# A change to a kernel

A Trainium2 kernel in raw Bass. Each change is traced through the code before it is run; then its result is given, and at the end why.

## The inputs

From the reference program:

~~~python
D_MODEL = 1024
BATCH = 1
SEQ = 1024
DEPTH = 1
DEC_BATCH = 8
DEC_SEQ = 1
PAST_LEN = 1024
PAGE_SIZE = 128
GROUPS = ((128, 1), (512, 4), (2048, 16))
N_GROUPS = 3
HD_A = 64
H_G = D_MODEL // 256
A_QKV = N_GROUPS * 3 * H_G * HD_A
A_OUT = H_G * HD_A
Q_BLOCK = 128
ATTN_SCALE = HD_A ** -0.5
N_BUCKETS = 32
REL_MAX_DIST = 2048
HB = D_MODEL // 128
DK = 128
DV = 128
B_QK = HB * DK
B_V = HB * DV
CONV_W = 4
CONV_DIM = 2 * B_QK + B_V
CHUNK = 64
N_IN = A_QKV + CONV_DIM + B_V + 2 * HB + 2 * D_MODEL
SPLIT_IDX = [A_QKV, A_QKV + CONV_DIM, A_QKV + CONV_DIM + B_V, A_QKV + CONV_DIM + B_V + HB,
             A_QKV + CONV_DIM + B_V + 2 * HB, A_QKV + CONV_DIM + B_V + 2 * HB + D_MODEL]
D_FF = -(-8 * D_MODEL // (3 * 256)) * 256
EPS = 1e-6
kernel_name = "hybrid_dilated_attn_gated_deltanet_decode_step"
_drawn_inputs = setup_inputs
def setup_inputs(seed: int = 0) -> dict:
    key = jax.random.key(seed)
    ks = jax.random.split(key, 22)
    f32 = jnp.float32
    nrm = lambda k, shape: jax.random.normal(k, shape, f32)
    lens = [min(w, PAST_LEN) for (w, _) in GROUPS]
    dt = jnp.exp(jax.random.uniform(ks[12], (DEPTH, HB), f32, math.log(1e-3), math.log(1e-1)))
    return {
        'x_prompt': nrm(ks[0], (BATCH, SEQ, D_MODEL)),
        'x_sample': nrm(ks[1], (DEC_BATCH, DEC_SEQ, D_MODEL)),
        'cache_kv_w128': nrm(ks[2], (DEPTH, DEC_BATCH, lens[0], 2, H_G, HD_A)),
        'cache_kv_w512': nrm(ks[3], (DEPTH, DEC_BATCH, lens[1], 2, H_G, HD_A)),
        'cache_kv_w2048': nrm(ks[4], (DEPTH, DEC_BATCH, lens[2], 2, H_G, HD_A)),
        'state_delta': 0.1 * nrm(ks[5], (DEPTH, DEC_BATCH, HB, DK, DV)),
        'state_conv': nrm(ks[6], (DEPTH, DEC_BATCH, CONV_W - 1, CONV_DIM)),
        'rel_bias': 0.5 * nrm(ks[7], (N_BUCKETS, N_GROUPS * H_G)),
        'norm_pre_mix': 1.0 + 0.02 * nrm(ks[8], (DEPTH, D_MODEL)),
        'w_in': nrm(ks[9], (DEPTH, D_MODEL, N_IN)) * D_MODEL ** -0.5,
        'conv_w': nrm(ks[10], (DEPTH, CONV_W, CONV_DIM)) * CONV_W ** -0.5,
        'a_log': jnp.log(jax.random.uniform(ks[11], (DEPTH, HB), f32, 1.0, 16.0)),
        'dt_bias': dt + jnp.log(-jnp.expm1(-dt)),
        'norm_delta': 1.0 + 0.02 * nrm(ks[13], (DEPTH, DV)),
        'w_branch_a': nrm(ks[14], (DEPTH, A_OUT, D_MODEL)) * A_OUT ** -0.5,
        'w_branch_b': nrm(ks[15], (DEPTH, B_V, D_MODEL)) * B_V ** -0.5,
        'w_out': nrm(ks[16], (DEPTH, D_MODEL, D_MODEL)) * D_MODEL ** -0.5,
        'norm_post_mix': 1.0 + 0.02 * nrm(ks[17], (DEPTH, D_MODEL)),
        'norm_pre_ffn': 1.0 + 0.02 * nrm(ks[18], (DEPTH, D_MODEL)),
        'w_ffn_in': nrm(ks[19], (DEPTH, D_MODEL, 2 * D_FF)) * D_MODEL ** -0.5,
        'w_ffn_out': nrm(ks[20], (DEPTH, D_FF, D_MODEL)) * D_FF ** -0.5,
        'norm_post_ffn': 1.0 + 0.02 * nrm(ks[21], (DEPTH, D_MODEL)),
    }
def setup_inputs(seed=0):
    import zlib
    import numpy as np
    out = dict(_drawn_inputs(seed))
    spreads = {}
    factors = {'norm_delta': 3.446, 'norm_post_mix': 3.485, 'norm_pre_ffn': 3.508, 'norm_post_ffn': 4.752}
    for name, (base, spread) in spreads.items():
        noise = np.random.default_rng([zlib.crc32(name.encode()), seed]).standard_normal(out[name].shape)
        drawn = base * np.exp(spread * noise) if base else spread * noise
        out[name] = __import__('jax').numpy.asarray(drawn.astype(out[name].dtype))
    for name, factor in factors.items():
        out[name] = (out[name] * factor).astype(out[name].dtype)
    return out
~~~

## The kernel

This version passes the check below. Parts that the changes do not touch are left out, as marked.

~~~python
import math
from contextlib import ExitStack
import concourse.bass as bass
from concourse import mybir
FP = mybir.dt.float32
FR = mybir.dt.float32r
ACT = mybir.ActivationFunctionType
ALU = mybir.AluOpType
AX = mybir.AxisListType
P = 128
D = 1024
L = 1024
NS = 8
NT = L // P
T = L + NS
KT = D // P
NG, HA, HD = 3, 4, 64
HB, DK = 8, 128
# ... lines 19 to 21 left out
FF = 2816
FT = FF // P
# ... lines 24 to 32 left out
    def __init__(self, sem, per=1, skip=0):
        self.sem, self.per, self.skip = sem, per, skip
    def at(self, turn, step=1):
        return turn * self.per + (step - self.skip)
class Filler:
# ... lines 38 to 45 left out
    def finish(self):
        self.upto(1 << 20)
def sums(per_slot):
    return [sum(per_slot[:p + 1]) for p in range(len(per_slot))]
def build(nc, a, o):
    ctx = ExitStack()
    with ctx:
        n_names = [0]
        def sb(stack, name, shape, dt=FP):
            return stack.enter_context(nc.sbuf_tensor(name, shape, dt))
        def pb(stack, name):
            return stack.enter_context(nc.psum_tensor(name, [P, 512], FP))
        live = []
        def sem(name):
            n_names[0] += 1
            live.append(nc.alloc_semaphore(name=f"{name}_{n_names[0]}"))
            return live[-1]
        def clear_semaphores():
            with nc.Block() as block:
                @block.gpsimd
                def _(pool):
                    for x in live:
                        pool.sem_clear(x)
# ... lines 69 to 73 left out
        def start(eng, amount, *sems):
            for x in sems:
                eng.sem_inc(x, amount)
        def dram(name, shape):
            return nc.dram_tensor(name, shape, FP, kind="Internal").ap()
        gate_scr = dram("gate_scr", (2, HB, P, T))
        ob_scr = dram("ob_scr", (HB, P, T))
        x1_scr = dram("x1_scr", (T, D))
        mix_scr = dram("mix_scr", (KT, P, T))
        act_scr = dram("act_scr", (FT, P, T))
        bias_scr = dram("bias_scr", (NG * HA, P, 3 * P))
        early = ExitStack()
        xT_hi = sb(early, "xT_hi", [P, KT, T], FR)
        xT_lo = sb(early, "xT_lo", [P, KT, T], FR)
        ident = sb(early, "ident", [P, P])
# ... lines 89 to 95 stand in the diff
                rows = [sb(s, f"rows{j}{tag}", [P, D]) for j in range(2)]
                normed = [sb(s, f"normed{j}{tag}", [P, D]) for j in range(2)]
                sq = sb(s, f"sq{tag}", [P, D])
                wrow = sb(s, f"wrow{tag}", [P, D])
                stat = sb(s, f"stat{tag}", [P, 2, 4])
                loaded = [ev("loaded"), ev("loaded")]
                const, squared = sem("const"), [ev("squared", 3, -1), ev("squared", 3, -1)]
                made = [ev("made", 1, -1), ev("made", 1, -1)]
                turned = [ev("turned", 2, -1), ev("turned", 2, -1)]
                hi_done = [ev("hi", 2), ev("hi", 2)]
                lo_done = [ev("lo", 2, -1), ev("lo", 2, -1)]
                eps = sem("eps")
                def tiles(eng, stage, finish):
                    def run(i, stage_next):
                        stage(eng, i, 1, P, i * 2 + 1)
                        finish(eng, i, 0, P, i * 2)
                        stage_next(i)
                        finish(eng, i, 1, P, i * 2 + 1)
                    stage(eng, 0, 0, P, 0)
                    with eng.Fori(0, NT // 2 - 1) as i:
                        run(i, lambda i: stage(eng, i + 1, 0, P, i * 2 + 2))
                    run(NT // 2 - 1, lambda i: stage(eng, NT // 2, 0, NS, NT))
                    finish(eng, NT // 2, 0, NS, NT)
                def nothing(*_):
                    pass
                def load(sp, i, j, n, t):
                    sp.wait_ge(made[j].sem, made[j].at(i, 0))
                    sp.dma_start(rows[j][:n], row_tile(t)).then_inc(loaded[j].sem, 16)
                def stats(act, i, j, n, t):
                    act.wait_ge(loaded[j].sem, i * 16 + 16)
# ... lines 126 to 132 left out
                    nc.scalar.activation(stat[:n, j, 1:2], stat[:n, j, 0:1], ACT.Ln, scale=1.0 / D,
                                         bias=stat[:n, 0, 3:4]).then_inc(squared[j].sem, 1)
                    act.wait_ge(squared[j].sem, squared[j].at(i, 2))
                    nc.scalar.activation(stat[:n, j, 2:3], stat[:n, j, 1:2], ACT.Exp,
                                         scale=-0.5).then_inc(squared[j].sem, 1)
                def split_hi(act, i, j, n, t):
                    for half in range(2):
                        act.wait_ge(turned[j].sem, turned[j].at(i, half + 1))
                        src = banks[2 * j + half][:].rearrange("p (k c) -> p k c", k=4)[:, :, :n]
                        nc.scalar.activation(
                            xT_hi[:, 4 * half:4 * half + 4, bass.ds(t * P, n)], src,
                            ACT.Copy).then_inc(hi_done[j].sem, 1)
                def center(v, i, j, n, t):
                    v.wait_ge(squared[j].sem, squared[j].at(i, 3))
                    v.wait_ge(turned[j].sem, turned[j].at(i, 0))
                    nc.vector.scalar_tensor_tensor(normed[j][:n], rows[j][:n], stat[:n, j, 2:3],
                                                   wrow[:n], ALU.mult, ALU.mult).then_inc(made[j].sem, 1)
                def split(v, i, j, n, t):
                    for half in range(2):
                        v.wait_ge(hi_done[j].sem, hi_done[j].at(i, half + 1))
                        src = banks[2 * j + half][:].rearrange("p (k c) -> p k c", k=4)[:, :, :n]
                        at = (slice(None), slice(4 * half, 4 * half + 4), bass.ds(t * P, n))
                        nc.vector.tensor_tensor(xT_lo[at], src, xT_hi[at].bitcast(FP),
                                                ALU.subtract).then_inc(lo_done[j].sem, 1)
                def turn(pe, i, j, n, t):
                    pe.wait_ge(made[j].sem, made[j].at(i))
                    for half in range(2):
                        pe.wait_ge(lo_done[j].sem, lo_done[j].at(i, half - 1) if half else lo_done[j].at(i, 0))
                        for k in range(4):
                            last = nc.tensor.transpose(banks[2 * j + half][:, k * P:k * P + n],
                                                       normed[j][:n, (4 * half + k) * P:(4 * half + k + 1) * P],
                                                       ident[:n, :n])
                        last.then_inc(turned[j].sem, 1)
                with nc.Block() as block:
                    @block.sync
                    def _(sp):
                        sp.dma_start(wrow[:], weight.partition_broadcast(P)).then_inc(const, 16)
                        sp.dma_start(ident[:], a["c_ident"]).then_inc(const, 16)
                        tiles(sp, load, nothing)
                    @block.vector
                    def _(v):
                        start(v, 1, *(e.sem for e in made + lo_done))
                        nc.vector.memset(stat[:, :, 3:4], EPS).then_inc(eps, 1)
                        v.wait_ge(const, 32)
                        tiles(v, center, split)
                    @block.scalar
                    def _(act):
                        nc.scalar.preload_act_table_set("natural_log_exp_and_others")
                        start(act, 1, *(e.sem for e in squared))
                        act.wait_ge(eps, 1)
                        tiles(act, stats, split_hi)
                    @block.tensor
                    def _(pe):
                        start(pe, 1, *(e.sem for e in turned))
                        pe.wait_ge(const, 32)
                        tiles(pe, nothing, turn)
        xs = a["x_sample"].rearrange("b s d -> (b s) d")
        xp = a["x_prompt"][0]
        norm_block(lambda t: xs if isinstance(t, int) and t == NT else xp[bass.ds(t * P, P)],
                   a["norm_pre_mix"][0])
        beta_all = sb(early, "beta_all", [P, HB, NT + 1])
        gcol = sb(early, "gcol", [P, HB, NT + 1])
        stage_g = sb(early, "stage_g", [P, 4, HB, NT])
# ... lines 196 to 201 stand in the diff
            return nc.vector.tensor_tensor(dst, src, hi.bitcast(FP), ALU.subtract)
        def passes(out, stat_hi, stat_lo, mov_hi, mov_lo, start, stop):
            nc.tensor.matmul(out, stat_lo, mov_hi, start=start, stop=False)
            nc.tensor.matmul(out, stat_hi, mov_lo, start=False, stop=False)
            return nc.tensor.matmul(out, stat_hi, mov_hi, start=False, stop=stop)
        w_in = a["w_in"][0].rearrange("(k p) n -> p k n", p=P)
        def beta_decay_steps(s):
            raw = sb(s, "ba_raw", [P, KT, 16]); hi = sb(s, "ba_hi", [P, KT, 16], FR)
            lo = sb(s, "ba_lo", [P, KT, 16], FR)
            ch = sb(s, "ba_ch", [16, T]); tok = sb(s, "ba_tok", [P, NT + 1, 16])
# ... lines 212 to 219 left out
            def load(sp):
                with nc.allow_non_contiguous_dma(reason="16 columns"):
                    sp.dma_start(raw[:], w_in[:, :, BA0:BA0 + 16]).then_inc(ld, 16)
# ... lines 223 to 225 left out
            def pe_first(pe):
                pe.wait_ge(sp_lo, 1)
                for g in range(3):
                    c = slice(g * G3, (g + 1) * G3)
                    for k in range(KT):
                        last = passes(banks[g][:16, :G3], hi[:, k], lo[:, k], xT_hi[:, k, c], xT_lo[:, k, c],
# ... lines 232 to 248 left out
            def act_first(act):
                act.wait_ge(ld, 64)
                split_weights_hi(act, hi[:], raw[:]).then_inc(sp_hi, 1)
                nc.scalar.activation(ea[:], par[:, 0], ACT.Exp).then_inc(ac, 1)
                for g in range(3):
                    act.wait_ge(pj, g + 1)
                    nc.scalar.activation(ch[:, g * G3:(g + 1) * G3], banks[g][:16, :G3], ACT.Copy).then_inc(evac, 1)
            def act_second(act):
# ... lines 257 to 265 left out
                nc.scalar.activation(eg_s[:].rearrange("p n h b -> p (n h b)"), banks[4][:, 2 * HB * NT:2 * HB * NT + 2 * HB * NS], ACT.Copy).then_inc(ac, 1)
                act.wait_ge(ac, 6)
                nc.scalar.activation(eg_s[:, 0], eg_s[:, 0], ACT.Exp).then_inc(ac, 1)
            def dve_first(v):
                v.wait_ge(sp_hi, 1)
                split_lo(v, lo[:], raw[:], hi[:]).then_inc(sp_lo, 1)
                nc.vector.memset(x[:], 0.0).then_inc(dv, 1)
            def dve_second(v):
# ... lines 274 to 280 left out
                nc.vector.tensor_tensor(x[:, HB:], x[:, HB:], par[:, 1].unsqueeze(2).to_broadcast([P, HB, NT + 1]),
                                        ALU.add).then_inc(tk, 1)
# ... lines 283 to 288 left out
                nc.vector.tensor_tensor(x[:], x[:], t[:], ALU.add).then_inc(dv, 1)
# ... lines 290 to 302 left out
                part = [banks[4][:, 64 * i:64 * i + 64].rearrange("p (h c) -> p h c", h=HB) for i in range(2)]
                nc.vector.tensor_copy(stage_g[:, 1], part[0]).then_inc(dv, 1)
                nc.vector.tensor_copy(gls[:], part[1]).then_inc(dv, 1)
                v.wait_ge(dv, 11)
                nc.vector.tensor_scalar(stage_g[:, 2], stage_g[:, 1], -0.5 * math.log(DK), None, ALU.add).then_inc(dv, 1)
                nc.vector.tensor_tensor(stage_g[:, 0], stage_g[:, 1], lnb[:, :, :NT], ALU.add)
                nc.vector.tensor_tensor(stage_g[:, 3], gls[:], stage_g[:, 1], ALU.subtract).then_inc(dv, 1)
# ... lines 310 to 318 left out
            def _(v):
                nc.vector.memset(ident_ones[:], 1.0).then_inc(ones_set, 1)
                v.wait_ge(ones_set, 1)
# ... lines 322 to 340 left out
        def bias_steps(s):
# ... lines 342 to 360 left out
            def copies(v):
                v.wait_ge(ld, 48)
                nc.vector.tensor_copy(wide[:], table[:].unsqueeze(2).to_broadcast([33, NG * HA, P])).then_inc(spread, 1)
                for n in range(NG * HA):
                    v.wait_ge(mm, n + 1)
                    nc.vector.tensor_copy(res[:, n], banks[n % 8][:, :3 * P]).then_inc(cp, 1)
# ... lines 367 to 371 left out
        def attention_block():
            with ExitStack() as s, nc.Block() as block:
                KV, Q = 2 * HA * HD, HA * HD
# ... lines 375 to 404 left out
                def blocks(g, t):
# ... lines 406 to 420 left out
                def _(sp):
# ... lines 422 to 434 left out
                    for g in range(NG):
# ... lines 436 to 440 left out
                        for t in range(NT + 1):
                            if t == NT:
                                wt(sp, "kv_ev", g, t + 1)
                                dst = o[("kv128_s", "kv512_s", "kv2048_s")[g]][0, :, 0].rearrange("b s h d -> b (s h d)")
# ... lines 445 to 466 left out
                def _(pe):
# ... lines 468 to 491 left out
                    def scores(g, t):
# ... lines 493 to 495 left out
                        for h in range(HA):
                            m, r = h // 2, 64 * (h % 2)
                            dst = banks[h % 2][:, m * 256 + 256 - P * len(ks):m * 256 + 256]
# ... lines 499 to 549 left out
                def _(act):
# ... lines 551 to 567 left out
                    def kv_steps(g):
                        for t in range(NT + 1):
# ... lines 570 to 574 left out
                            dst = kv2[g % 2][:, t] if t < NT else kv_s[:, g]
# ... lines 576 to 665 left out
        def merge_steps(s):
# ... lines 667 to 685 left out
            def merge(v):
# ... lines 687 to 708 left out
                def part(g):
# ... lines 710 to 736 left out
        def sample_attention_block():
            with ExitStack() as s, nc.Block() as block:
# ... lines 739 to 825 left out
                def _(sp):
                    sp.dma_start(table[:32], a["rel_bias"]).then_inc(const_ld, 16)
                    sp.dma_start(table[32:33], a["c_ones"][0:1, :NG * HA]).then_inc(const_ld, 16)
                    sp.dma_start(onehot[:], a["c_onehot_s"]).then_inc(const_ld, 16)
                    for g, (name, step) in enumerate((("cache_kv_w128", 1), ("cache_kv_w512", 4), ("cache_kv_w2048", 16))):
                        rows = a[name][0].rearrange("b r s h d -> r b (s h d)")[::step]
                        sp.dma_start(cache[g][:NKEY[g]], rows).then_inc(cache_ld[g], 16)
                    merge_load(sp)
                    with nc.allow_non_contiguous_dma(reason="96 scores change partitions"):
                        c.reached(sp, "self")
                        sp.dma_start(scr[:], self_[:]).then_inc(moved, 16)
                        sp.wait_ge(moved, 16)
                        for b in range(NS):
                            sp.dma_start(self_r[HA * b:HA * b + HA], scr[b].rearrange("g h -> h g")).then_inc(moved, 16)
                        sp.wait_ge(moved, 16 * 9)
                @block.tensor
                def _(pe):
# ... lines 843 to 873 left out
                    for m in range(2):
                        bank = banks[1 + m]
                        for g in range(NG):
                            nc.tensor.matmul(bank[:, :2 * NS], kv_s[:, g, 256 + m * P:256 + (m + 1) * P],
                                             pd[:, g, m].rearrange("p b e -> p (b e)"), start=(g == 0), stop=False,
                                             skip_group_check=True)
# ... lines 880 to 889 left out
                def _(act):
                    nc.scalar.preload_act_table_set("natural_log_exp_and_others")
                    c.reached(act, "max")
                    nc.scalar.activation(S[:], S[:], ACT.Exp, bias=st[:, 1:2], accum_out=st[:, 2:3]).then_inc(expd, 1)
                    merge_exps(act)
        def pair_block(name, turns, nk_a, rhs_a, rhs_b, w_a, w_b, gates, out_scr, prelude=None):
            nk = nk_a + KT
            with ExitStack() as s, nc.Block() as block:
                raw = [sb(s, f"{name}_raw{j}", [P, nk, P]) for j in range(2)]
                hi = [sb(s, f"{name}_hi{j}", [P, nk, P], FR) for j in range(2)]
                lo = [sb(s, f"{name}_lo{j}", [P, nk, P], FR) for j in range(2)]
# ... lines 901 to 904 left out
                loaded = [sem("p_loaded") for _ in range(2)]; gate_in = [sem("p_gates") for _ in range(2)]
                hi_done = [sem("p_hi") for _ in range(2)]; lo_done = [sem("p_lo") for _ in range(2)]
                group = [sem("p_group") for _ in range(2)]; tile_done = [sem("p_tile") for _ in range(2)]
                drained = [sem("p_drained") for _ in range(3)]
                joined = [sem("p_joined") for _ in range(2)]; stored = [sem("p_stored") for _ in range(2)]
                tanh_done, silu_done = sem("p_tanh"), sem("p_silu")
# ... lines 911 to 927 left out
                def _(sp):
                    with sp.Fori(0, turns // 2) as i:
                        for j in range(2):
                            n = 2 * i + j
                            sp.wait_ge(lo_done[j], 1 + i)
                            sp.dma_start(raw[j][:, :nk_a], w_a(n)).then_inc(loaded[j], 16)
                            sp.dma_start(raw[j][:, nk_a:], w_b(n)).then_inc(loaded[j], 16)
                            if gates:
                                sp.wait_ge(joined[j], 1 + i)
                                for g, dst in ((0, ta[j]), (1, tb[j])):
                                    sp.dma_start(dst[:], gate_scr[g, bass.ds(n, 1)].rearrange("o p t -> (o p) t")
                                                 ).then_inc(gate_in[j], 16)
                a_hi, a_lo = sem("p_a_hi"), sem("p_a_lo")
                @block.tensor
                def _(pe):
                    start(pe, 1, *tile_done)
                    if prelude is not None:
                        pe.wait_ge(a_lo, 1)
                    with pe.Fori(0, turns // 2) as i:
                        for j in range(2):
                            n = 2 * i + j
                            pe.wait_ge(lo_done[j], 1 + i + 1)
                            for c in range(3):
                                pe.wait_ge(drained[c], 1 + n)
                                for k in range(nk_a):
                                    passes(banks[c][:, :G3], hi[j][:, k], lo[j][:, k], rhs_a[0][:, k, cs[c]],
                                           rhs_a[1][:, k, cs[c]], k == 0, k == nk_a - 1)
                                for k in range(KT):
                                    last = passes(banks[3 + c][:, :G3], hi[j][:, nk_a + k], lo[j][:, nk_a + k],
                                                  rhs_b[0][:, k, cs[c]], rhs_b[1][:, k, cs[c]], k == 0, k == KT - 1)
                                last.then_inc(group[c] if c < 2 else tile_done[j], 1)
                def act_split(act, i, j):
                    act.wait_ge(tile_done[j], 1 + i)
                    act.wait_ge(loaded[j], 32 * i + 32)
                    nc.scalar.activation(hi[j][:], raw[j][:], ACT.Copy).then_inc(hi_done[j], 1)
                def act_join(act, i, j):
                    if not gates:
                        act.wait_ge(joined[j], 1 + i)
                        for c in range(3):
                            group_done(act, i, j, c)
                            nc.scalar.activation(ta[j][:, cs[c]], banks[c][:, :G3], ACT.Tanh, scale=0.5
                                                 ).then_inc(tanh_done, 1)
                    act.wait_ge(joined[j], 1 + i + 1)
                    act.dma_start(out_scr[bass.ds(2 * i + j, 1)].rearrange("o p t -> (o p) t"), y[j][:]
                                  ).then_inc(stored[j], 16)
                @block.scalar
                def _(act):
                    nc.scalar.preload_act_table(ACT.Tanh)
                    start(act, 16, *stored)
                    if prelude is not None:
                        split_weights_hi(act, rhs_a[0][:], prelude).then_inc(a_hi, 1)
                    turns_of(act, act_split, act_join)
                    for j in range(2):
                        act.wait_ge(stored[j], 16 + 16 * (turns // 2))
                def dve_split(v, i, j):
                    v.wait_ge(hi_done[j], i + 1)
                    split_lo(v, lo[j][:], raw[j][:], hi[j][:]).then_inc(lo_done[j], 1)
                def dve_join(v, i, j):
                    n = 2 * i + j
                    v.wait_ge(stored[j], 16 + 16 * i)
                    if gates:
                        v.wait_ge(gate_in[j], 32 * i + 32)
                    for c in range(3):
                        if gates:
                            group_done(v, i, j, c)
                            nc.vector.tensor_tensor(y[j][:, cs[c]], banks[c][:, :G3], ta[j][:, cs[c]], ALU.mult)
                            nc.vector.tensor_tensor(y2[j][:, cs[c]], banks[3 + c][:, :G3], tb[j][:, cs[c]],
                                                    ALU.mult).then_inc(drained[c], 1)
                        else:
                            v.wait_ge(tanh_done, 3 * n + c + 1)
                            nc.vector.scalar_tensor_tensor(y[j][:, cs[c]], ta[j][:, cs[c]], 1.0, banks[c][:, :G3],
                                                           ALU.add, ALU.mult).then_inc(silu_done, 1)
                            v.wait_ge(silu_done, 3 * n + c + 1)
                            last = nc.vector.scalar_tensor_tensor(y[j][:, cs[c]], y[j][:, cs[c]], 0.5,
                                                                  banks[3 + c][:, :G3], ALU.mult, ALU.mult
                                                                  ).then_inc(drained[c], 1)
                    v.wait_ge(drained[2], 1 + n + 1)
                    if gates:
                        nc.vector.tensor_tensor(y[j][:], y[j][:], y2[j][:], ALU.add).then_inc(joined[j], 1)
                    else:
                        nc.vector.tensor_copy(mark[:], mark[:]).then_inc(joined[j], 1)
                mark = sb(s, f"{name}_mark", [P, 1])
                marked = sem("p_mark")
                @block.vector
                def _(v):
                    start(v, 1, *lo_done, *joined, *drained)
                    nc.vector.memset(mark[:], 0.0).then_inc(marked, 1)
                    v.wait_ge(marked, 1)
                    if prelude is not None:
# ... lines 1017 to 1022 stand in the diff
            pieces = kc // kp
            with ExitStack() as s, nc.Block() as block:
                slots = 4
                w_raw = [sb(s, f"{name}_wr{j}", [P, kp, D]) for j in range(slots)]
                w_hi = sb(s, f"{name}_wh", [P, kc, D], FR); w_lo = sb(s, f"{name}_wl", [P, kc, D], FR)
                st_raw = [sb(s, f"{name}_sr{j}", [P, kc, P]) for j in range(2)]
                st_hi = [sb(s, f"{name}_sh{j}", [P, kc, P], FR) for j in range(2)]
                st_lo = [sb(s, f"{name}_sl{j}", [P, kc, P], FR) for j in range(2)]
                part = sb(s, f"{name}_part", [P, NT + 1, D]) if chunks > 1 else None
# ... lines 1032 to 1038 left out
                prod = [sem("r_prod") for _ in range(2)]; drained = [sem("r_drained") for _ in range(2)]
                xld = [sem("r_xld") for _ in range(2)]; const = sem("r_const")
                normed = [sem("r_norm") for _ in range(2)]
                stats = [sem("r_stats") for _ in range(2)]; stored = [sem("r_stored") for _ in range(2)]
# ... lines 1043 to 1054 left out
                def tiles_of(eng, q, stage, weights, finish, turn_in=nothing):
# ... lines 1056 to 1059 left out
                    finish(eng, q, 0, 0, P)
                    finish(eng, q, 0, 1, P)
                    with eng.Fori(1, NT // 2 - 1) as i:
                        stage(eng, q, i, 1, P)
                        finish(eng, q, i, 0, P)
# ... lines 1065 to 1105 left out
                def _(pe):
                    def product(pe, q, i, j, n):
                        pe.wait_ge(lo_d[j], 1 + use(q, i, j) + 1)
                        pe.wait_ge(drained[j], 1 + use(q, i, j))
                        for half in range(2):
                            for k in range(kc):
                                c = slice(half * 512, half * 512 + 512)
                                last = passes(banks[2 * j + half][:n, :], st_hi[j][:, k, :n], st_lo[j][:, k, :n],
                                              w_hi[:, k, c], w_lo[:, k, c], k == 0, k == kc - 1)
                        last.then_inc(prod[j], 1)
                    def first_two(pe, q):
                        for j in range(2):
                            pe.wait_ge(lo_d[j], 1 + use(q, 0, j) + 1)
                            pe.wait_ge(drained[j], 1 + use(q, 0, j))
# ... lines 1120 to 1151 left out
                def _(act):
# ... lines 1153 to 1162 left out
                    def finish(act, q, i, j, n):
                        t = 2 * i + j
                        if chunks == 1 or q < chunks - 1:
# ... lines 1166 to 1170 left out
                            for half in range(2):
                                c = slice(half * 512, half * 512 + 512)
                                dst = y[j][:n, c] if chunks == 1 else part[:n, bass.ds(t, 1), c].rearrange("p o c -> p (o c)")
                                last = nc.scalar.activation(dst, banks[2 * j + half][:n, :], ACT.Copy)
                            last.then_inc(drained[j], 1)
                        if q == chunks - 1:
# ... lines 1177 to 1185 left out
                            nc.scalar.activation(stat[:n, j, 2:3], stat[:n, j, 1:2], ACT.Exp,
                                                 scale=-0.5).then_inc(stats[j], 1)
                            act.wait_ge(normed[j], 1 + 2 * i + 2)
                            act.dma_start(out(t), y[j][:n]).then_inc(stored[j], 16)
                            if next_norm is not None:
# ... lines 1191 to 1193 left out
                                nc.scalar.activation(next_stat[:n, j, 1:2], next_stat[:n, j, 0:1], ACT.Ln,
                                                     scale=1.0 / D, bias=stat[:n, j, 3:4]).then_inc(next_stats[j], 1)
                                act.wait_ge(next_stats[j], 3 * i + 2)
                                nc.scalar.activation(next_stat[:n, j, 2:3], next_stat[:n, j, 1:2], ACT.Exp,
                                                     scale=-0.5).then_inc(next_stats[j], 1)
# ... lines 1199 to 1219 left out
                def _(v):
# ... lines 1221 to 1229 left out
                    def finish(v, q, i, j, n):
# ... lines 1231 to 1314 left out
        def heads_block():
# ... lines 1316 to 1321 left out
            zs, tanh, z_half = sb(s, "zs", [P, T]), sb(s, "tanh", [P, T]), sb(s, "z_half", [P, T])
# ... lines 1323 to 1435 left out
            def project_act(act, h, prev):
                kind, first, end, more = bounds(h)
                def hi(h, m):
# ... lines 1439 to 1511 left out
            def project_dve(v, h, prev):
                kind, first, end, more = bounds(h)
                def lo(h, m):
# ... lines 1515 to 1816 left out
            def recur_dve(v, i, fill):
# ... lines 1818 to 1830 left out
                for b in range(2):
                    wt(v, "turned", i, b + 5)
                    bank = banks[(7, 3)[b]][:].rearrange("p (a b) -> p a b", a=4)
# ... lines 1834 to 1842 left out
                def bounded(n):
                    wt(v, "rb", i, n + 1)
                    dst = ea if n < 2 else eq
# ... lines 1846 to 1955 left out
                if isinstance(i, int):
                    for b in range(2):
                        cs = slice(512 * b, 512 * b + 512)
                        v.wait_ge(ob_hi, HB + b)
                        split_lo(v, xT_lo[:, HB - 1, cs], ob_out[:, cs], xT_hi[:, HB - 1, cs]).then_inc(ob_lo, 1)
                    v.wait_ge(ob_hi, HB + 2)
                    split_lo(v, xT_lo[:, :, L:], ob_s[:], xT_hi[:, :, L:]).then_inc(ob_lo, 1)
            with nc.Block() as block:
# ... lines 1964 to 2005 left out
                @block.gpsimd
                def _(pool):
                    for h in range(HB):
                        if h:
                            pool.wait_ge(s_out, 16 * h)
                        pool.dma_start(S0[:], a["state_delta"][0, :, h].rearrange("b k v -> k b v")).then_inc(s_ld, 16)
                        pool.wait_ge(s_ld, 16 * h + 16)
                        inc(nc.gpsimd.tensor_tensor(S0[:], S0[:], eg_s[:, 0, h].unsqueeze(2).to_broadcast([P, NS, P]),
                                                    ALU.mult), "s_dec")
                        pool.wait_ge(E["s_add"].sem, E["s_add"].at(h, 2))
                        pool.dma_start(o["delta_s"][0, :, h].rearrange("b k v -> k b v"), S0[:]).then_inc(s_out, 16)
                    pool.wait_ge(s_out, 16 * HB)
                @block.tensor
                def _(pe):
                    constants_turn(pe)
                    constants_over(pe)
                    pipelined(pe, project_pe, recur_pe, lag=0)
                @block.scalar
                def _(act):
                    start(act, 16, gout, st_dma, out_dma)
                    constants_over(act)
                    pipelined(act, project_act, recur_act, 1,
                              lambda: nc.scalar.preload_act_table_set("natural_log_exp_and_others"))
                    act.wait_ge(gout, 16 + HB * 32)
                    act.wait_ge(st_dma, 16 + HB * 16)
                    act.wait_ge(out_dma, 16 + (HB - 1) * 16)
                @block.vector
                def _(v):
                    nc.vector.memset(ub[:], 0.0).then_inc(cleared, 1)
                    constants_take(v)
                    start(v, 1, *(E[x].sem for x in ("ob", "ssq", "s_oln", "s_add")))
                    pipelined(v, project_dve, recur_dve)
        heads_block()
        hs.close()
        mix_stack = ExitStack()
        oa_hi = sb(mix_stack, "oa_hi", [P, 2, T], FR); oa_lo = sb(mix_stack, "oa_lo", [P, 2, T], FR)
        clear_semaphores()
        wa_v = a["w_branch_a"][0].rearrange("(k p) n -> p k n", p=P)
        wb_v = a["w_branch_b"][0].rearrange("(k p) n -> p k n", p=P)
        wf_v = a["w_ffn_in"][0].rearrange("(k p) n -> p k n", p=P)
        xT = (xT_hi, xT_lo)
# ... lines 2047 to 2060 stand in the diff
                  rows_of(o["y_prompt"][0], o["y_sample"].rearrange("b s d -> (b s) d")))
def shape_constants():
    import numpy as np
    f = np.float32
    t = np.arange(P)
    i, j = t[:, None], t[None, :]
    far = f(1e30)
    sums = np.stack([i <= j, np.ones((P, P), bool)])
    mask = np.stack([np.where(j > i, far, -far), np.where(j >= i, far, -far)])
    levels = np.stack([(i // (2 * s) == j // (2 * s)) & ((i // s) % 2 == 1) & ((j // s) % 2 == 0)
# ... lines 2071 to 2074 left out
    for g, dil in enumerate((1, 4, 16)):
# ... lines 2076 to 2078 left out
        step, last = (2, HD - 1) if g == 2 else (1, P)
# ... lines 2080 to 2088 left out
    return {"c_ident": np.eye(P, dtype=f), "c_sums": sums.astype(f), "c_mask": mask.astype(f),
# ... lines 2090 to 2115 left out
~~~

## The check

Each version is built for the chip and then run in the instruction-level simulator with its race detector on. The run must end, and the outputs must be finite and agree with the reference within bounds. A version can fail by a data race, a semaphore race, a deadlock, NaN or inf, wrong values, a read of memory that it has not written, or a refusal by the build. The simulator fills memory that was never written with NaN and refuses most reads of bytes that still belong to an earlier tile.

## Change 1, to the kernel above

~~~diff
--- before.py
+++ after.py
@@ -89,7 +89,6 @@
         norm_dv = sb(early, "norm_dv", [P, 1])
         conv_new = sb(early, "conv_new", [P, 24, 3 + NS])
         ident_ones = sb(early, "ones", [P, P])
-        oaT = sb(early, "oaT", [P, 2, T])
         banks = [pb(ctx, f"bank{i}") for i in range(8)]
         def norm_block(row_tile, weight, tag=""):
             with ExitStack() as s:
@@ -196,6 +195,8 @@
         eglast = sb(early, "eglast", [P, HB, NT])
         eg_s = sb(early, "eg_s", [P, 2, HB, NS])
         ob_s = sb(early, "ob_s", [P, HB, NS])
+        oa_stack = ExitStack()
+        oaT = sb(oa_stack, "oaT", [P, 2, T])
         def split_weights_hi(act, dst, src):
             return nc.scalar.activation(dst, src, ACT.Copy)
         def split_lo(v, dst, src, hi):
@@ -1017,6 +1018,212 @@
                         v.wait_ge(a_hi, 1)
                         split_lo(v, rhs_a[1][:], prelude, rhs_a[0][:]).then_inc(a_lo, 1)
                     turns_of(v, dve_split, dve_join)
+        def ffn_block(w_gate, w_up):
+            turns, H, Q = FT, T // 2, T // 4
+            A11, A12, S1, S2, S4, S3, N22 = range(7)
+            with ExitStack() as s, nc.Block() as block:
+                t_hi = sb(s, "f_thi", [P, 3, 4, H], FR); t_lo = sb(s, "f_tlo", [P, 3, 4, H], FR)
+                raw = sb(s, "f_raw", [P, 2, KT, P]); sums = sb(s, "f_sums", [P, 3, 4, P])
+                hi0, lo0 = sb(s, "f_hi0", [P, 7, 4, P], FR), sb(s, "f_lo0", [P, 7, 4, P], FR)
+                with ExitStack() as place:
+                    full = [[sb(place, f"f_x{p}{b}", [P, 4, Q]) for b in range(4)] for p in range(2)]
+                hi = hi0, sb(s, "f_hi1", [P, 7, 4, P], FR)
+                lo = lo0, sb(s, "f_lo1", [P, 7, 4, P], FR)
+                u2 = [sb(s, f"f_u{p}", [P, Q]) for p in range(2)]; c22 = [sb(s, f"f_c22{p}", [P, Q]) for p in range(2)]
+                c12 = [sb(s, f"f_c12{p}", [P, Q]) for p in range(2)]; c21 = [sb(s, f"f_c21{p}", [P, Q]) for p in range(2)]
+                t1 = [sb(s, f"f_t1{p}", [P, Q]) for p in range(2)]
+                t2 = u2
+                y = sb(s, "f_y", [P, T])
+                loaded, summed, hi_done, lo_done = sem("f_ld"), sem("f_sum"), sem("f_hi"), sem("f_lo")
+                first, copied, combined, second, drained, tanh_done, half = (
+                    [sem("f_" + x) for _ in range(2)] for x in ("first", "copied", "comb", "second", "drained", "tanh", "half"))
+                full_done, t_hid, t_lod = ([sem("f_" + x) for _ in range(2)] for x in ("full", "thi", "tlo"))
+                joined, stored = sem("f_joined"), sem("f_stored")
+                c1 = [slice(p * Q, (p + 1) * Q) for p in range(2)]
+                c2 = [slice(H + p * Q, H + (p + 1) * Q) for p in range(2)]
+                up, down = slice(0, 4), slice(4, 8)
+                bank_a, bank_b, bank_c, bank_d = ([banks[4 * p + n][:, :Q] for p in range(2)] for n in range(4))
+                def parity(eng, body):
+                    with eng.Fori(0, turns // 2 - 1) as i:
+                        body(2 * i, 0, True)
+                        body(2 * i + 1, 1, True)
+                    body(turns - 2, 0, True)
+                    body(turns - 1, 1, False)
+                def sums_of_x(eng, ops, p):
+                    blocks = ((up, c1[p]), (up, c2[p]), (down, c1[p]), (down, c2[p]))
+                    x11, x12, x21, x22 = (x[:] for x in full[p])
+                    for x, (k, c) in zip(full[p], blocks):
+                        ops.tensor_tensor(x[:], xT_hi[:, k, c].bitcast(FP), xT_lo[:, k, c].bitcast(FP), ALU.add
+                                          ).then_inc(full_done[p], 1)
+                    eng.wait_ge(full_done[p], 4)
+                    ops.tensor_tensor(x11, x12, x11, ALU.subtract).then_inc(full_done[p], 1)
+                    ops.tensor_tensor(x12, x22, x12, ALU.subtract).then_inc(full_done[p], 1)
+                    eng.wait_ge(full_done[p], 6)
+                    ops.tensor_tensor(x22, x22, x11, ALU.subtract).then_inc(full_done[p], 1)
+                    eng.wait_ge(full_done[p], 7)
+                    ops.tensor_tensor(x21, x22, x21, ALU.subtract).then_inc(full_done[p], 1)
+                def t_parts(p, parts):
+                    q = slice(p * Q, (p + 1) * Q)
+                    x, t = (xT_hi, t_hi) if parts == "hi" else (xT_lo, t_lo)
+                    return ((0, 5, x[:, up, c2[p]]), (1, 6, t[:, 1, :, q]), (3, 7, t[:, 0, :, q]), (2, 8, t[:, 2, :, q]))
+                def x_hi(act, p):
+                    for n, made, dst in t_parts(p, "hi"):
+                        act.wait_ge(full_done[p], made)
+                        nc.scalar.activation(dst, full[p][n][:], ACT.Copy).then_inc(t_hid[p], 1)
+                def x_lo(eng, ops, p):
+                    parts = zip(t_parts(p, "hi"), t_parts(p, "lo"))
+                    for m, ((n, _, h), (_, _, dst)) in enumerate(parts):
+                        eng.wait_ge(t_hid[p], m + 1)
+                        ops.tensor_tensor(dst, full[p][n][:], h.bitcast(FP), ALU.subtract).then_inc(t_lod[p], 1)
+                @block.sync
+                def _(sp):
+                    with sp.Fori(0, turns) as n:
+                        sp.wait_ge(lo_done, 3 + 3 * n)
+                        sp.dma_start(raw[:, 0], w_gate(n)).then_inc(loaded, 16)
+                        sp.dma_start(raw[:, 1], w_up(n)).then_inc(loaded, 16)
+                @block.gpsimd
+                def _(pool):
+                    sums_of_x(pool, nc.gpsimd, 1)
+                    x_lo(pool, nc.gpsimd, 1)
+                @block.tensor
+                def _(pe):
+                    start(pe, 3, *second)
+                    def product(bank, a, j, x_hi, x_lo, opens):
+                        for k in range(4):
+                            nc.tensor.matmul(bank, lo[j][:, a, k], x_hi[:, k], start=opens and k == 0, stop=False,
+                                             skip_group_check=True)
+                            nc.tensor.matmul(bank, hi[j][:, a, k], x_lo[:, k], start=False, stop=False,
+                                             skip_group_check=True)
+                            last = nc.tensor.matmul(bank, hi[j][:, a, k], x_hi[:, k], start=False, stop=k == 3,
+                                                    skip_group_check=True)
+                        return last
+                    def run(n, j, more):
+                        pe.wait_ge(lo_done, 3 + 3 * n + 3)
+                        for p in range(2):
+                            q = slice(p * Q, (p + 1) * Q)
+                            pe.wait_ge(t_lod[p], 4)
+                            product(bank_b[p], S2, j, t_hi[:, 0, :, q], t_lo[:, 0, :, q], True)
+                            pe.wait_ge(drained[p], 3 * n + 1)
+                            product(bank_c[p], S1, j, xT_hi[:, up, c2[p]], xT_lo[:, up, c2[p]], True)
+                            pe.wait_ge(drained[p], 3 * n + 2)
+                            product(bank_d[p], S3, j, t_hi[:, 1, :, q], t_lo[:, 1, :, q], True)
+                            pe.wait_ge(drained[p], 3 * n + 3)
+                            product(bank_a[p], A11, j, xT_hi[:, up, c1[p]], xT_lo[:, up, c1[p]], True
+                                    ).then_inc(first[p], 1)
+                        for p in range(2):
+                            q = slice(p * Q, (p + 1) * Q)
+                            pe.wait_ge(combined[p], 2 * n + 2)
+                            product(bank_c[p], S4, j, xT_hi[:, down, c2[p]], xT_lo[:, down, c2[p]], False
+                                    ).then_inc(second[p], 1)
+                            product(bank_d[p], N22, j, t_hi[:, 2, :, q], t_lo[:, 2, :, q], False
+                                    ).then_inc(second[p], 1)
+                            product(bank_a[p], A12, j, xT_hi[:, down, c1[p]], xT_lo[:, down, c1[p]], False
+                                    ).then_inc(second[p], 1)
+                    parity(pe, run)
+                @block.scalar
+                def _(act):
+                    nc.scalar.preload_act_table(ACT.Tanh)
+                    start(act, 16, stored)
+                    def prepare(n, j):
+                        act.wait_ge(loaded, 32 * n + 32)
+                        nc.scalar.activation(hi[j][:, A11:S1], raw[:, 0].rearrange("p (h k) c -> p h k c", h=2), ACT.Copy
+                                             ).then_inc(hi_done, 1)
+                        act.wait_ge(summed, 4 * n + 4)
+                        nc.scalar.activation(hi[j][:, S1:S3], sums[:], ACT.Copy).then_inc(hi_done, 1)
+                        nc.scalar.activation(hi[j][:, S3:], raw[:, 1].rearrange("p (h k) c -> p h k c", h=2), ACT.Copy,
+                                             scale=-1.0).then_inc(hi_done, 1)
+                    def copies(n, p):
+                        act.wait_ge(first[p], n + 1)
+                        nc.scalar.activation(u2[p][:], bank_a[p], ACT.Copy).then_inc(copied[p], 1)
+                        nc.scalar.activation(c22[p][:], bank_c[p], ACT.Copy).then_inc(copied[p], 1)
+                    def run(n, j, more):
+                        copies(n, 0)
+                        if more:
+                            act.wait_ge(second[1], 3 * n + 3)
+                            prepare(n + 1, 1 - j)
+                        copies(n, 1)
+                        for p in range(2):
+                            act.wait_ge(drained[p], 3 + 3 * n + 2)
+                            nc.scalar.activation(t2[p][:], c12[p][:], ACT.Tanh, scale=0.5).then_inc(tanh_done[p], 1)
+                            act.wait_ge(second[p], 3 + 3 * n + 3)
+                            nc.scalar.activation(t1[p][:], bank_a[p], ACT.Tanh, scale=0.5).then_inc(tanh_done[p], 1)
+                        act.wait_ge(joined, 4 * n + 4)
+                        act.dma_start(act_scr[bass.ds(n, 1)].rearrange("o p t -> (o p) t"), y[:]).then_inc(stored, 16)
+                    for p in range(2):
+                        x_hi(act, p)
+                    prepare(0, 0)
+                    for p in range(2):
+                        act.wait_ge(t_lod[p], 4)
+                    parity(act, run)
+                    act.wait_ge(stored, 16 + 16 * turns)
+                @block.vector
+                def _(v):
+                    start(v, 3, lo_done, *drained)
+                    def add(n):
+                        v.wait_ge(loaded, 32 * n + 32)
+                        a11, a12, a21, a22 = raw[:, 0, :4], raw[:, 0, 4:], raw[:, 1, :4], raw[:, 1, 4:]
+                        nc.vector.tensor_tensor(sums[:, 0], a21, a22, ALU.add).then_inc(summed, 1)
+                        v.wait_ge(summed, 4 * n + 1)
+                        nc.vector.tensor_tensor(a21, a21, a11, ALU.subtract).then_inc(summed, 1)
+                        nc.vector.tensor_tensor(sums[:, 1], sums[:, 0], a11, ALU.subtract).then_inc(summed, 1)
+                        v.wait_ge(summed, 4 * n + 3)
+                        nc.vector.tensor_tensor(sums[:, 2], a12, sums[:, 1], ALU.subtract).then_inc(summed, 1)
+                    def low(n, j, part):
+                        v.wait_ge(hi_done, 3 * n + part + 1)
+                        blocks = (slice(A11, S1), slice(S1, S3), slice(S3, 7))[part]
+                        h, dst = hi[j][:, blocks].bitcast(FP), lo[j][:, blocks]
+                        if part == 1:
+                            ins = nc.vector.tensor_tensor(dst, sums[:], h, ALU.subtract)
+                        else:
+                            x = raw[:, part // 2].rearrange("p (h k) c -> p h k c", h=2)
+                            if part == 0:
+                                ins = nc.vector.tensor_tensor(dst, x, h, ALU.subtract)
+                            else:
+                                ins = nc.vector.scalar_tensor_tensor(dst, x, -1.0, h, ALU.mult, ALU.subtract)
+                        ins.then_inc(lo_done, 1)
+                    def combine(n, p):
+                        v.wait_ge(copied[p], 2 * n + 1)
+                        nc.vector.tensor_tensor(u2[p][:], u2[p][:], bank_b[p], ALU.add).then_inc(combined[p], 1)
+                        v.wait_ge(copied[p], 2 * n + 2)
+                        nc.vector.tensor_tensor(c22[p][:], c22[p][:], bank_d[p], ALU.add).then_inc(combined[p], 1)
+                        v.wait_ge(combined[p], 2 * n + 2)
+                        nc.vector.tensor_tensor(c22[p][:], c22[p][:], u2[p][:], ALU.add)
+                    def finish(n, p):
+                        v.wait_ge(second[p], 3 + 3 * n + 1)
+                        nc.vector.tensor_tensor(c12[p][:], bank_c[p], u2[p][:], ALU.add).then_inc(drained[p], 1)
+                        v.wait_ge(second[p], 3 + 3 * n + 2)
+                        nc.vector.tensor_tensor(c21[p][:], bank_d[p], u2[p][:], ALU.add).then_inc(drained[p], 1)
+                        v.wait_ge(stored, 16 + 16 * n)
+                        v.wait_ge(tanh_done[p], 2 * n + 1)
+                        nc.vector.scalar_tensor_tensor(y[:, c2[p]], t2[p][:], 1.0, c12[p][:], ALU.add, ALU.mult
+                                                       ).then_inc(half[p], 1)
+                        v.wait_ge(half[p], n + 1)
+                        nc.vector.scalar_tensor_tensor(y[:, c2[p]], y[:, c2[p]], 0.5, c22[p][:], ALU.mult, ALU.mult
+                                                       ).then_inc(joined, 1)
+                        v.wait_ge(tanh_done[p], 2 * n + 2)
+                        nc.vector.scalar_tensor_tensor(y[:, c1[p]], t1[p][:], 1.0, bank_a[p], ALU.add, ALU.mult
+                                                       ).then_inc(drained[p], 1)
+                        v.wait_ge(drained[p], 3 + 3 * n + 3)
+                        nc.vector.scalar_tensor_tensor(y[:, c1[p]], y[:, c1[p]], 0.5, c21[p][:], ALU.mult, ALU.mult
+                                                       ).then_inc(joined, 1)
+                    def run(n, j, more):
+                        combine(n, 0)
+                        if more:
+                            add(n + 1)
+                            low(n + 1, 1 - j, 0)
+                            low(n + 1, 1 - j, 1)
+                        combine(n, 1)
+                        if more:
+                            low(n + 1, 1 - j, 2)
+                        finish(n, 0)
+                        finish(n, 1)
+                    sums_of_x(v, nc.vector, 0)
+                    x_lo(v, nc.vector, 0)
+                    add(0)
+                    for part in range(3):
+                        low(0, 0, part)
+                    v.wait_ge(t_lod[1], 4)
+                    parity(v, run)
         def row_block(name, src_scr, nk, chunks, weight, norm_w, resid, out, next_norm=None):
             kc = nk // chunks
             kp = 1
@@ -2047,14 +2254,14 @@
         pair_block("mix", KT, 2, (oa_hi, oa_lo), xT, lambda n: wa_v[:, :, bass.ds(n * P, P)],
                    lambda n: wb_v[:, :, bass.ds(n * P, P)], True, mix_scr, oaT[:])
         mix_stack.close()
+        oa_stack.close()
         def rows_of(prompt, sample):
             def get(t):
                 return sample if isinstance(t, int) and t == NT else prompt[bass.ds(t * P, P)]
             return get
         row_block("wo", mix_scr, KT, 1, a["w_out"][0], a["norm_post_mix"][0], rows_of(xp, xs),
                   rows_of(x1_scr[:L], x1_scr[L:]), a["norm_pre_ffn"][0])
-        pair_block("ffn", FT, KT, xT, xT, lambda n: wf_v[:, :, bass.ds(n * P, P)],
-                   lambda n: wf_v[:, :, bass.ds(FF + n * P, P)], False, act_scr)
+        ffn_block(lambda n: wf_v[:, :, bass.ds(n * P, P)], lambda n: wf_v[:, :, bass.ds(FF + n * P, P)])
         early.close()
         row_block("fo", act_scr, FT, 2, a["w_ffn_out"][0], a["norm_post_ffn"][0],
                   rows_of(x1_scr[:L], x1_scr[L:]),
~~~

### Trace

1. Hunks in order.
   - `oaT` leaves `early`.
   - `oa_stack` is opened after `ob_s`, and `oaT` is allocated on it.
   - New `ffn_block` touches SBUF tiles `f_*`, all eight banks (first 258 columns), about 26 semaphores, and `xT_hi`/`xT_lo` in place.
   - `oa_stack.close()` comes after `mix_stack.close()`.
   - The second `pair_block` call becomes `ffn_block`.

2. Algebra. T=1032, H=516, Q=258.
   - Weights: `sums` holds S1=a21+a22, S2=S1-a11 and S4=a12-S2. The gate half of `raw` fills slots 0 and 1, and `sums` fills slots 2 to 4. `raw[:, 1]` with scale -1 gives a11-a21 (slot 5) and -a22 (slot 6). `range(7)` names them A11, A12, S1, S2, S4, S3, N22, which matches.
   - Inputs: x11 becomes T1=X12-X11, x12 becomes T3=X22-X12, x22 becomes T2=X22-T1, x21 becomes T4=T2-X21.
   - `t_parts` puts T1 over `x[:, up, c2[p]]`, T3 in t1, T2 in t0 and T4 in t2.
   - Banks first hold b=S2·T2, c=S1·T1, d=S3·T3, a=A11·X11. The second phase adds S4·X22 to c, -A22·T4 to d and A12·X21 to a.
   - U2=a+b, C22=U2+d+c (first phase), C12=c+U2, C21=d+U2, C11=a. This is Winograd's form exactly. The silu lines pair C12 with C22 and C11 with C21, as gate and up require.

3. Is X12 overwritten too early? ACT writes T1 into `xT_hi[:, up, c2[p]]` after `full_done[p]` reaches 5. The producer waits for 4 before its fifth instruction, so every read of X12 has ended. The lo write follows `t_hid[p]` at 1, hence also after those reads. Columns for p=0 (516..773) and p=1 (774..1031) are disjoint, so Pool and DVE do not meet. PE waits `t_lod[p], 4` before any use.

4. Chain in `sums_of_x`. Writes 1 to 4 are followed by a wait for 4. The two subtractions follow each other; the second overwrites x12 after the first reads it, a write after read on one engine with no wait between them. On Pool, each core works on its own 16 partitions, so no cross-core read arises, and the Trainium skill's warning about consecutive Pool instructions concerns partitions written by a different core. Waits 6 and 7 cover the remaining read-after-writes.

5. Overlay. `place` closes, so `full` (8×4128=33024 B) should share bytes with `f_hi1`, `f_lo1` (28672 B together), `u2`, `c22` and the start of `c12`, if the allocator is stack-like. When is the first such write? ACT passes `t_lod[0]` and `t_lod[1]` at 4 before `parity(act, run)`, so `prepare(1, 1)` and `copies(0, 0)` come after the last reads of `full`. `lo[1]` is written after `hi_done` 4, later still; `c12` is written after `second`. Each part of a tile is written before that part is first read. `prepare(0, 0)` uses `hi0`, allocated before `full` and not shared.

6. Loader. Turn 0: sp waits `lo_done` 3, met by `start(v, 3, ...)`; two DMAs bring `loaded` to 32. Turn 1 waits 6, after the three low parts of turn 0. Low part 2 follows `hi_done` 3, so ACT and DVE are finished with `raw`. Turn 21 waits 66. The two DMAs share a semaphore, but only the full count of both is awaited.

7. Weight slots. `prepare(n+1, 1-j)` waits `second[1]` at 3n+3. For n=0 the start value 3 meets it; for n=1 it needs 6, the end of turn 0, whose slot is being reused. PE writes finish in program order, so earlier products are done too. `lo[1-j]` follows through `hi_done`. `sums` is rewritten only after `loaded` 32(n+2), which follows `lo_done` of turn n.

8. PSUM. `drained[p]` starts at 3 and gains 3 a turn in order c, d, a. PE waits 3n+1 before c, 3n+2 before d, 3n+3 before a: turn 1 needs 4, 5, 6, each the preceding turn's matching read. Bank b has no drained wait; its reader increments `combined` first, and PE passed 2n+2 in the former turn. The second phase waits `combined` 2n+2, which follows both ACT copies and DVE's reads of b and d. ACT reads a, then `tanh_done` 2n+2 releases DVE's read of a. ACT and DVE never hold one bank together.
   With start=True only on each bank's first matmul and one group per bank, the second phase finds the written bits set and adds.

9. Does `t2 = u2` clobber? ACT waits `drained[p]` at 3+3n+2, after both adds that read `u2`; the unsignalled c22 add precedes them on DVE. The next `copies` follow `joined` 4n+4, after the last read of t2, t1 and c22. `y` is reused after `stored` 16+16n, and two stores are never in flight together because the next `joined` needs that wait. `half`, `tanh_done` and `drained` 3+3n+3 cover the y, c12 and c21 chains.

10. Deadlock, turn n. ACT copies p=0, then prepares, needing `second[1]` at 3n+3 (the former turn's), `loaded` and `summed`. DVE combines p=0, adds, then does low 0 and 1; ACT copies p=1; DVE combines p=1, then low 2, then finishes. PE's second phase needs both combines, which precede finish. Tanh p=0 waits DVE's two drains, DVE then waits tanh; p=1 is alike. Turn 21 has more=False and no preparation on either side. `parity` covers 0..19, then 20 and 21. No cycle.

11. Space. `early` now: 66048 for xT plus 4708 for the printed small tiles = 70756. Block: 49536+8192+6144+57344+10320+4128=135664. Total 206420 B against about 212992 usable, 6572 spare. `oaT` (8256) had to go, and it is closed first. Its last reader printed is the mix prelude. Whether a left-out line allocates on `early` after it is not printed.

12. Operands. Every DVE instruction takes at most one PSUM input; Pool touches only SBUF. 258 columns fit a bank. All tiles start at partition 0. Pool writing float32r lo values is new among printed lines, and the Trainium skill does not say whether it is refused.

13. Weighing. No fault was followed to failure. The riskiest access is the overlay of `full` by `hi[1]`, `lo[1]` and `u2`, closed by `act.wait_ge(t_lod[p], 4)` for both p before `parity(act, run)`. What remains is the builder's view of released tiles and the Pool output type. The forecast is a pass.

Verdict before the run: it passes the check (chance of passing: 79 in 100).

### Result

The version passed the check. It also gave the right result on a Trainium2 chip.

## Why change 1 passed

A near version failed with a data race:

~~~text
RaceCondition: Single-core race (core 0)
WRITE(f_u0) without proper synchronization with prior op READ(f_x12) which is Pool instruction #41, but this WRITE is only synchronized with Pool instructions through #37.
Prior Instruction I-8507 :  PL TensorTensor wait:S[f_thi_258]>=4 out=[dt.float32r@f_tlo_set+4386:[[6192, 128], [516, 4], [1, 258]]] in=[dt.float32@f_x12_set:[[1032, 128], [1, 1032]], dt.float32@f_thi_set+4386:[[6192, 128], [516, 4], [1, 258]]] op=AluOpType.subtract  update:S[f_tlo_260]++1
[cut]
~~~

From that version to this one:

~~~diff
--- before.py
+++ after.py
@@ -1141,6 +1141,4 @@
                         if more:
                             act.wait_ge(second[1], 3 * n + 3)
-                            for p in range(2):
-                                act.wait_ge(t_lod[p], 4)
                             prepare(n + 1, 1 - j)
                         copies(n, 1)
@@ -1155,4 +1153,6 @@
                         x_hi(act, p)
                     prepare(0, 0)
+                    for p in range(2):
+                        act.wait_ge(t_lod[p], 4)
                     parity(act, run)
                     act.wait_ge(stored, 16 + 16 * turns)
@@ -1223,4 +1223,5 @@
                     for part in range(3):
                         low(0, 0, part)
+                    v.wait_ge(t_lod[1], 4)
                     parity(v, run)
         def row_block(name, src_scr, nk, chunks, weight, norm_w, resid, out, next_norm=None):
~~~

The weak place is memory reuse. When `place` closes, the eight `full` tiles (33024 B) share bytes with later tiles. `f_hi1` and `f_lo1` take 28672 B, so `f_u0` covers 28672 to 29704, while `f_x12` covers 24768 to 28896: 224 bytes in common, and the rest of `f_u0` lies on the next tile.

Pool reads `f_x12` last, in the fourth `x_lo` subtraction for p=1. ACT's first `copies(0, 0)` writes `u2[0]` after `first[0]`. Of the two `t_lod` counts, PE has by then waited only for `t_lod[0]`. ACT's own wait for `full_done[1]` at 8 in `x_hi` covers Pool's p=1 sums, but nothing there covers Pool's p=1 `x_lo` subtractions.

In the passing version `act.wait_ge(t_lod[p], 4)` for both p stands before `parity(act, run)`, hence before `copies(0, 0)`. DVE also has `v.wait_ge(t_lod[1], 4)`.

The near version put the ACT wait after `copies(n, 0)`. Its message names `WRITE(f_u0)` against Pool's read of `f_x12`, ordered only through Pool #37 instead of #41. The writer is not printed; likely it is that ACT copy. The rule, from code and message: the first writer of reused bytes must be ordered after their last reader.

The trace in hindsight. The forecast was right. Step 5 decided it: it set `full` against `f_hi1`, `f_lo1`, `u2`, `c22` and the start of `c12`, and closed the reuse with the ACT waits before the first `copies(0, 0)`. It left the DVE wait on `t_lod[1]` unnamed. Step 5 rested on a guessed stack-like allocator; the message supports it, since `f_u0` meets `f_x12`. Steps 11 and 12 left open unseen `early` tiles and Pool's float32r output; the pass and the right chip result settle both for this kernel.

To carry over. When a block reuses the bytes of scratch tiles released early, find the first write to each overlapping byte and check that its engine has waited for the last reader on every engine, including one whose work the consuming matmul has not yet needed.
